# A change to a kernel

A Trainium2 kernel in Tile. Each change is traced through the code before it is run; then its result is given, and at the end why.

## The inputs

From the reference program:

~~~python
D_MODEL = 1024
BATCH = 1
SEQ = 2048
DEPTH = 2
CHUNK = 64
QBLK = 128
HEAD_DIM = 64
NORM_EPS = 1e-6
A_HEADS = 4
A_QK_WIDTH = A_HEADS * 2 * HEAD_DIM
A_VDIM = 2 * HEAD_DIM
A_WIDTH = A_HEADS * A_VDIM
B_HEADS = 8
B_WIDTH = B_HEADS * HEAD_DIM
C_HEADS = 8
C_KV_HEADS = 2
C_GROUP = C_HEADS // C_KV_HEADS
C_WIDTH = C_HEADS * HEAD_DIM
C_KV_WIDTH = C_KV_HEADS * HEAD_DIM
WINDOW = 128
WIN_CHUNKS = WINDOW // CHUNK
D_HEADS = 8
D_WIDTH = D_HEADS * HEAD_DIM
D_LEFT_CHUNKS = 8
D_BAND = (D_LEFT_CHUNKS + 1) * CHUNK
REL_MAX = 256
REL_SIZE = REL_MAX + CHUNK
EVEN_SPLITS = (A_QK_WIDTH, A_QK_WIDTH, A_WIDTH, A_WIDTH, B_WIDTH, B_WIDTH, B_WIDTH, B_WIDTH, B_HEADS)
ODD_SPLITS = (C_WIDTH, C_KV_WIDTH, C_KV_WIDTH, C_WIDTH, D_WIDTH, D_WIDTH, D_WIDTH, D_WIDTH)
P_EVEN = sum(EVEN_SPLITS)
P_ODD = sum(ODD_SPLITS)
MIX_EVEN = A_WIDTH + B_WIDTH
MIX_ODD = C_WIDTH + D_WIDTH
kernel_name = "hybrid_chunk_causal_attn_trunk"
_drawn_inputs = setup_inputs
def setup_inputs(seed: int = 0) -> dict:
    key = jax.random.key(seed)
    ne = (DEPTH + 1) // 2
    no = DEPTH // 2
    ks = jax.random.split(key, 23)
    def nrm(k, shape, s):
        return s * jax.random.normal(k, shape, jnp.float32)
    def gain(k, shape):
        return 1.0 + 0.1 * jax.random.normal(k, shape, jnp.float32)
    return {
        "x": jax.random.normal(ks[0], (BATCH, SEQ, D_MODEL), jnp.float32),
        "even_ln_g": gain(ks[1], (ne, D_MODEL)),
        "even_w_in": nrm(ks[2], (ne, D_MODEL, P_EVEN), D_MODEL ** -0.5),
        "even_w_out": nrm(ks[3], (ne, MIX_EVEN, D_MODEL), MIX_EVEN ** -0.5),
        "a_q_norm_g": gain(ks[4], (ne, HEAD_DIM)),
        "a_k_norm_g": gain(ks[5], (ne, HEAD_DIM)),
        "a_lambda_q1": nrm(ks[6], (ne, HEAD_DIM), 0.1),
        "a_lambda_k1": nrm(ks[7], (ne, HEAD_DIM), 0.1),
        "a_lambda_q2": nrm(ks[8], (ne, HEAD_DIM), 0.1),
        "a_lambda_k2": nrm(ks[9], (ne, HEAD_DIM), 0.1),
        "a_subln_g": gain(ks[10], (ne, A_VDIM)),
        "b_q_norm_g": gain(ks[11], (ne, HEAD_DIM)),
        "b_k_norm_g": gain(ks[12], (ne, HEAD_DIM)),
        "b_forget_bias": 3.0 + nrm(ks[13], (ne, B_HEADS), 0.5),
        "odd_ln_g": gain(ks[14], (no, D_MODEL)),
        "odd_w_in": nrm(ks[15], (no, D_MODEL, P_ODD), D_MODEL ** -0.5),
        "odd_w_out": nrm(ks[16], (no, MIX_ODD, D_MODEL), MIX_ODD ** -0.5),
        "c_q_norm_g": gain(ks[17], (no, HEAD_DIM)),
        "c_k_norm_g": gain(ks[18], (no, HEAD_DIM)),
        "c_sinks": nrm(ks[19], (no, C_HEADS), 0.5),
        "d_q_norm_g": gain(ks[20], (no, HEAD_DIM)),
        "d_k_norm_g": gain(ks[21], (no, HEAD_DIM)),
        "d_rel_bias": nrm(ks[22], (no, D_HEADS, REL_SIZE), 0.5),
    }
def setup_inputs(seed=0):
    import zlib
    import numpy as np
    out = dict(_drawn_inputs(seed))
    spreads = {}
    factors = {'a_lambda_q1': 6.566,
     'a_lambda_k2': 8.0,
     'b_q_norm_g': 5.909,
     'b_k_norm_g': 6.595,
     'odd_ln_g': 2.875,
     'c_q_norm_g': 6.991,
     'c_k_norm_g': 6.98,
     'c_sinks': 8.0,
     'd_q_norm_g': 8.0,
     'd_k_norm_g': 8.0,
     'd_rel_bias': 3.949}
    for name, (base, spread) in spreads.items():
        noise = np.random.default_rng([zlib.crc32(name.encode()), seed]).standard_normal(out[name].shape)
        drawn = base * np.exp(spread * noise) if base else spread * noise
        out[name] = jnp.asarray(drawn.astype(out[name].dtype))
    for name, factor in factors.items():
        out[name] = (out[name] * factor).astype(out[name].dtype)
    return out
~~~

## The kernel

This version passes the check below. Parts that the changes do not touch are left out, as marked.

~~~python
import math
from contextlib import ExitStack
import concourse.bass as bass
import concourse.tile as tile
from concourse import mybir
from concourse._compat import with_exitstack
from concourse.masks import make_identity
F32 = mybir.dt.float32
F32R = mybir.dt.float32r
F16 = mybir.dt.float16
BF16 = mybir.dt.bfloat16
I32 = mybir.dt.int32
AF = mybir.ActivationFunctionType
ALU = mybir.AluOpType
AX = mybir.AxisListType
P = 128
SEQ = 2048
DM = 1024
NT = SEQ // P
KB = DM // P
EPS = 1e-6
# ... lines 22 to 27 stand in the diff
        self.st, self.x, self.p, self.q, self.v, self.ahead = st, x, p, q, v, ahead
    def t(self):
        def run():
            for g in [self.st[k] for k in ("fink", "fin") if k in self.st]:
                for _ in g:
                    pass
        return [(0.4, run)]
def merge(streams):
    order = []
    for si, (lo, hi, pieces) in enumerate(streams):
        total = sum(c for c, _ in pieces) or 1.0
        at = 0.0
# ... lines 40 to 42 left out
    for _, _, _, f in sorted(order, key=lambda o: o[:3]):
        f()
class Trunk:
    def __init__(self, ctx, tc, t):
        self.ctx, self.tc, self.nc, self.t = ctx, tc, tc.nc, t
# ... lines 48 to 59 stand in the diff
        self.pT = pool("pT", 2, space=bass.MemoryType.PSUM)
        self.pO = pool("pO", 1, space=bass.MemoryType.PSUM)
        self.idf = self.const.tile([P, P], F32, name="idf")
        one = self.const.tile([P, 1], F32, name="one")
        nc.vector.memset(one[:], 1.0)
        nc.scalar.activation(one[:], one[:], AF.Exp)
# ... lines 66 to 72 stand in the diff
            nc.sync.dma_start(g[:], t[f"ln{i}"])
# ... lines 74 to 84 stand in the diff
    def split(self, hi, lo, src, hi_eng, lo_eng):
        nc = self.nc
        if hi_eng is nc.scalar:
            nc.scalar.activation(hi, src, AF.Copy)
        else:
# ... lines 90 to 105 stand in the diff
        g = self.const.tile([P, 64], F32, name=name)
# ... lines 107 to 185 stand in the diff
        n = nq + nk
        sq = ap.tile([P, n, 64], F32, tag="sq", name="sq", bufs=1)
        nc.scalar.activation(sq[:].rearrange("p h d -> p (h d)"), z[:, :n * 64], AF.Square)
        ssq = self.sm.tile([P, n], F32, tag="ssq", name="ssq")
        nc.vector.tensor_reduce(out=ssq[:], in_=sq[:], axis=AX.X, op=ALU.add)
# ... lines 191 to 199 left out
        hl = ap.tile([P, n, 2, 64], F32R, tag="hl", name="hl", bufs=2)
        self.split(hl[:, :, 0], hl[:, :, 1], zn, nc.vector, nc.gpsimd)
        yield
        pt = self.pT.tile([P, n, P], F32R, tag="t", name="ptq")
# ... lines 204 to 207 left out
        if nk:
            nc.scalar.activation(kdst, p32[:, nq:], AF.Copy)
        if nq:
            qT = ap.tile([P, 2, nq, P], F32R, tag="qT", name="qT", bufs=2)
            nc.scalar.activation(qT[:, 0], p32[:, :nq], AF.Copy)
# ... lines 213 to 225 stand in the diff
            for kb in range(KB):
# ... lines 227 to 237 stand in the diff
    def v_split(self, z, inv, heads):
        nc = self.nc
        nc.vector.tensor_tensor(out=z, in0=z, in1=inv[:], op=ALU.mult)
        V = self.kvp.tile([P, heads, 2, P // heads], F16, tag="V", name="V", bufs=19)
        self.split(V[:, :, 0], V[:, :, 1], z.rearrange("p (h d) -> p h d", h=heads), nc.scalar, nc.gpsimd)
        return V
    def weights_T(self, w, n, scale=PSC):
        nc, ap = self.nc, self.ap
        hl = ap.tile([P, 2048], F16, tag="ph", name="ph", bufs=3)
        nc.scalar.activation(hl[:, :n], w, AF.Copy, scale=scale)
        nc.vector.scalar_tensor_tensor(out=hl[:, n:2 * n], in0=w, scalar=scale, in1=hl[:, :n], op0=ALU.mult, op1=ALU.subtract)
        pt = ap.tile([P, 16, P], F16, tag="pt", name="pT", bufs=PTB)
        nc.sync.dma_start_transpose(out=pt[:, :2 * n // P], in_=hl[:, :2 * n])
        return pt[:, :2 * n // P].rearrange("p (a b) q -> p a b q", a=2)
# ... lines 252 to 258 stand in the diff
            o = g[:] if len(mul.shape) == 2 else g[:].rearrange("p (h d) -> p h d", h=mul.shape[1])
            nc.gpsimd.tensor_tensor(out=o, in0=o, in1=mul, op=ALU.mult)
        return g
    def qk_row(self, row_st, q, ks, slot, kb0, m, bias, scale, last=None):
# ... lines 263 to 272 left out
        def piece(i, b, n):
            if i == 0:
                state["mx"] = self.sm.tile([P, 8], F32, tag="mx", name="mx")
            if (b - kb0) // 8 >= len(row_st["rows"]):
                row_st["rows"].append((self.ap.tile([P, 1024], F32, tag="row", name="row", bufs=6), min(8, kb0 + m - b)))
            row = row_st["rows"][-1][0]
            c0 = (b - kb0) % 8 * P if kb0 == 0 else (b - kb0) * P
            ps = self.pS.tile([P, 512], F32, tag="s", name="pss")
# ... lines 281 to 284 left out
            for off, nn, bt in bias(b, n):
                c = state["ci"]
                nc.vector.tensor_tensor_reduce(
                    out=row[:, c0 + off:c0 + off + nn], in0=ps[:, off:off + nn], in1=bt, op0=ALU.add, op1=ALU.min,
                    scale=-scale, scalar=state["prev"], accum_out=state["mx"][:, c:c + 1])
# ... lines 290 to 301 left out
        rows = row_st["rows"]
        for i, (row, hm) in enumerate(rows):
# ... lines 304 to 306 left out
    def two_sums(self, st, own=True):
# ... lines 308 to 313 left out
    def heads_av(self, nh, items, r, gate, dst):
        nc, ap = self.nc, self.ap
        st = {}
        def mm(own):
            if "O" not in st:
                st["O"] = self.pO.tile([P, nh, P], F32, tag="o", name="OT")
            O = st["O"]
# ... lines 321 to 324 left out
        def end():
            O = st["O"]
            o = ap.tile([P, nh, 64], F32, tag="oT", name="oT", bufs=2)
# ... lines 328 to 337 left out
        pieces.append((0.0, end))
        return pieces
    def ktile(self, ks, tb):
# ... lines 341 to 347 stand in the diff
        def mk(tb):
            st = {}
            m = tb + 1
            def p():
                def z():
                    if "z" not in st:
                        st["z"] = self.pz.tile([P, 512], F32, tag="z", name="z")
# ... lines 355 to 366 stand in the diff
                        self.forget_gate(st, tb)
                    next(g)
                    vs.append(self.v_split(z[:, 256:384], u["inv"], 1))
                    st["gate"] = self.silu2(z[:, 384:512], self.subg[:])
# ... lines 371 to 373 left out
            def bias(b, n):
# ... lines 375 to 406 left out
            def v():
                def mm(j, n):
                    if j == 0:
                        st["O"] = self.pO.tile([P, 2, P], F32, tag="o", name="OA")
                    O = st["O"]
# ... lines 412 to 416 left out
                def end():
                    O, gate = st["O"], st["gate"]
                    sq = ap.tile([P, P], F32, tag="oT", name="oT", bufs=2)
# ... lines 420 to 424 left out
                    nc.vector.tensor_tensor(out=o[:], in0=o[:], in1=u["sc"][:], op=ALU.mult)
                    nc.scalar.activation(sq[:], o[:], AF.Square, accum_out=ss[:])
                    y = self.rstd(ss[:], 1, P, "x")
                    nc.vector.scalar_tensor_tensor(out=o[:], in0=o[:], scalar=y[:, 0:1], in1=gate[:], op0=ALU.mult, op1=ALU.mult)
                    nc.sync.dma_start(self.mix[0][tb][:, h * P:h * P + P], o[:])
                pieces = [(0.178 * min(4, m - j), lambda j=j: mm(j, min(4, m - j))) for j in range(0, m, 4)]
                pieces.append((0.0, end))
# ... lines 432 to 438 stand in the diff
        bias_t = {}
        def prep(tb):
            if kind == "B":
                if tb % 4 == 0:
                    for h in range(2):
                        b = bias_t[tb // 4, h] = self.bp.tile([P, 512], F32, tag="bias", name="biasB", bufs=9)
# ... lines 445 to 448 left out
        def mk(tb):
# ... lines 450 to 452 left out
            def p():
                def z():
                    if "z" not in st:
                        st["z"] = self.pz.tile([P, 512], F32, tag="z", name="z")
# ... lines 457 to 466 stand in the diff
                    vs.append(self.v_split(z[:, 256:384], us["inv"], 2))
                    st["gate"] = self.silu2(z[:, 384:512], us["sc"][:])
# ... lines 469 to 472 left out
            def bias(h, b, n):
# ... lines 474 to 480 left out
                db = ap.tile([P, P], F32, tag="db", name="db", bufs=2)
# ... lines 482 to 503 left out
    def relbias(self, h):
        nc = self.nc
        f = self.ap.tile([P, 640], F32, tag="row", name="flip", bufs=6)
        src = self.t["d_rel"][h:h + 1, 0:640]
        nc.sync.dma_start(f[:], bass.AP(tensor=src.tensor, offset=src.offset, ap=[[1, P], [1, 640]]))
        b = self.bp.tile([P, 640], F32, tag="biasD", name=f"biasD{h}", bufs=4)
        for i in range(2):
            ps = self.pS.tile([P, 512], F32, tag="s", name="psb")
            nc.tensor.matmul(ps[:, :320], self.anti[:], f[:, 320 * i:320 * i + 320], start=True, stop=True)
            nc.vector.tensor_copy(b[:, 320 * i:320 * i + 320], ps[:, :320])
# ... lines 514 to 520 stand in the diff
            st = {}
# ... lines 522 to 525 left out
            def p():
# ... lines 527 to 529 left out
                    return st[k]
# ... lines 531 to 537 stand in the diff
                        vs.append(self.v_split(z2[:, 128:256], us["inv"], 2))
                        next(g)
# ... lines 540 to 550 stand in the diff
                    next(g)
                    st["fin"] = g
                return pieces + self.proj(st, lambda: zf("z")[:], W, 512) + [(0.45, post)]
            def q():
                def piece(g2):
                    if g2 == 0:
                        st["row"] = ap.tile([P, 4, w], F32, tag="row", name="rowC", bufs=6)
                        st["st"] = self.sm.tile([P, 4, 3], F32, tag="stC", name="stC", bufs=3)
                    row, sst = st["row"], st["st"]
                    ps = self.pS.tile([P, 2, w], F32, tag="s", name="psC")
# ... lines 561 to 570 left out
                    for i in range(2):
                        g = 2 * g2 + i
                        hh = 4 * kv + g
                        nc.vector.tensor_tensor_reduce(
                            out=row[:, g], in0=ps[:, i], in1=self.biasC[:, off:off + w], op0=ALU.add, op1=ALU.min,
                            scale=-float(2.0 ** (-8.0 * (hh + 1) / 8)),
# ... lines 577 to 584 left out
            def v():
                def wt(g, j):
                    return lambda: st["T"][:, :, g * m + j]
                return self.heads_av(
                    4, [(g, wt(g, j), lambda j=j: vs[kb0 + j][:, kv], j == 0, j == m - 1) for g in range(4) for j in range(m)],
# ... lines 590 to 610 stand in the diff
                    res = st["res"] = self.ap.tile([P, DM], F32, tag="row", name="res", bufs=6)
                    nc.sync.dma_start(res[:], self.t["x"][tb * P:tb * P + P, :] if layer == 0 else self.x1[tb][:])
                pieces.append((0.0, load))
                for n in range(2):
                    def z(n=n):
                        if n not in st:
                            st[n] = self.pz.tile([P, 512], F32, tag="z", name="zo")
                        return st[n][:]
# ... lines 619 to 625 stand in the diff
                return pieces
            return Step(st, x, p)
        return [mk(tb) for tb in range(NT)]
    def forget(self, st):
# ... lines 630 to 637 stand in the diff
        g = self.sm.tile([16, P], F32, tag="fg", name="fg", bufs=1)
        nc.vector.tensor_reduce(out=g[:], in_=ps[0:16, 0:256].rearrange("p (a t) -> p t a", a=2), axis=AX.X, op=ALU.add)
# ... lines 640 to 646 stand in the diff
        nc.vector.scalar_tensor_tensor(out=a[:], in0=y[:], scalar=-1.0, in1=y[:], op0=ALU.mult, op1=ALU.max)
        nc.scalar.activation(a[:], a[:], AF.Exp, scale=-1.0)
        nc.scalar.activation(a[:], a[:], AF.Ln, bias=1.0)
        nc.vector.scalar_tensor_tensor(out=a[:], in0=y[:], scalar=0.0, in1=a[:], op0=ALU.min, op1=ALU.subtract)
# ... lines 651 to 655 left out
        c = self.bp.tile([8, 512], F32, tag="bias", name="fc", bufs=9)
# ... lines 657 to 660 left out
    def forget_constants(self):
        nc, t, c = self.nc, self.t, self.const
        self.ones8 = c.tile([8, 1], F32, name="ones8")
        nc.vector.memset(self.ones8[:], 1.0)
# ... lines 665 to 671 stand in the diff
        nc, t, c = self.nc, self.t, self.const
        v = self.vec = self.ap.tile([P, 912], F32, tag="row", name="vec", bufs=6)
        nc.sync.dma_start(v[:], t["vec"].broadcast_to([P, 912]))
# ... lines 675 to 677 left out
        self.bf = c.tile([P, 8], F32, name="bf")
# ... lines 679 to 700 left out
        it = self.ap.tile([P, 512], I32, tag="row", name="iot", bufs=6)
        f = self.ap.tile([P, 512], F32, tag="row", name="iof", bufs=6)
# ... lines 703 to 709 left out
    def drive(self, steps, events):
        N = len(steps)
        D, XD, TD = 2, 4, 1
        wp, wt, wq, wv = (0, 1), (0, .2), (0, .9), (.4, 1)
# ... lines 714 to 758 left out
        at = 0.0
        for i in range(-XD, N + 1):
# ... lines 761 to 767 left out
            merge([(*wp, paced(timed(get(i + D, "p"), *wp, at, w), slack)), (*wt, get(i + TD, "t")),
                   (*wq, marked(timed(get(i, "q"), *wq, at, w))), (*wv, marked(timed(get(i - 1, "v"), *wv, at, w)))])
            at += w
# ... lines 771 to 784 stand in the diff
        units = []
        def after(anchor, f):
            n = len(nc.cur_bb.bb.instructions)
            f()
            info = mybir.DependencyInfo(mybir.DependencyClass.Sync, mybir.DependencyReason.SCHED_ONLY)
            for i in nc.cur_bb.bb.instructions[n:]:
# ... lines 791 to 854 stand in the diff
        def dist0():
            self.distA = self.bp.tile([P, SEQ - P], F16, name="distA")
            self.diagA = self.bp.tile([P, 4 * P], F32, name="diagA")
            self.ndist(self.diagA[:], 3 * P, self.distA[:], SEQ - P)
            nc.vector.memset(self.diagA[0:64, 4 * P - 64:], NEG)
# ... lines 860 to 871 stand in the diff
            self.bp = stack.enter_context(tc.tile_pool(name="b1", bufs=1))
            self.biasC = self.bp.tile([P, 256], F32, name="biasC")
# ... lines 874 to 889 left out
def lay_out(inputs):
# ... lines 891 to 895 left out
    we, wo = f["even_w_in"][0], f["odd_w_in"][0]
    xT = np.ascontiguousarray(f["x"][0].reshape(NT, P, KB, P).transpose(0, 3, 2, 1).reshape(NT, P, KB * P))
    gains = lambda g: np.ascontiguousarray(g[0].reshape(KB, P).T)
    w0 = [slab(we, sum((r(g * 512 + h * 128, 128) for g in range(4)), [])) for h in range(4)]
    w0 += [slab(we, sum((r(2048 + g * 512 + j * 128, 128) for g in range(4)), [])) for j in range(4)]
    wf = np.ascontiguousarray(we[:, 4096:4104].reshape(KB, P, 8).transpose(1, 0, 2))
    wc = [slab(wo, r(kv * 256, 256) + r(768 + kv * 256, 256)) for kv in range(2)]
    wckv = slab(wo, r(512, 256))
    wd = [slab(wo, sum((r(1280 + g * 512 + j * 128, 128) for g in range(4)), [])) for j in range(4)]
# ... lines 905 to 913 left out
def kernel(**inputs):
# ... lines 915 to 921 left out
    for name, a in lay_out(inputs).items():
        a = _np.ascontiguousarray(a)
        arrays[f"in_{name}_dram"] = a
        args.append(nc.dram_tensor(f"in_{name}_dram", a.shape, _mybir.dt.from_np(a.dtype), kind="ExternalInput").ap())
    args.append(nc.dram_tensor("out_0_dram", (SEQ, DM), F32, kind="ExternalOutput").ap())
# ... lines 927 to 930 left out
~~~

## The check

Each version is built for the chip and then run in the instruction-level simulator with its race detector on. The run must end, and the outputs must be finite and agree with the reference within bounds. A version can fail by a data race, a semaphore race, a deadlock, NaN or inf, wrong values, a read of memory that it has not written, or a refusal by the build. The simulator fills memory that was never written with NaN and refuses most reads of bytes that still belong to an earlier tile. Tile gives a tile its slot at its first write; tiles of one tag take their slots in the order in which the code first writes them, while other ready work may be reordered; a deadlock over slots is found when the kernel is built.

## Change 1, to the kernel above

~~~diff
--- before.py
+++ after.py
@@ -22,6 +22,7 @@
 NEG = -1e30
 SCRATCH = 1024
 PTB = 6
+RES = frozenset([0, 1] + list(range(2, NT - 2, 2)))
 PSC = 2.0 ** 15
 class Step:
     def __init__(self, st, x, p, q=None, v=None, ahead=9):
@@ -48,12 +49,13 @@
         nc = self.nc
         pool = lambda name, bufs, **k: ctx.enter_context(tc.tile_pool(name=name, bufs=bufs, **k))
         self.const = pool("const", 1)
-        self.wp = pool("wp", 22)
+        self.wp = pool("wp", 11)
         self.xp = pool("xp", 4)
         self.kvp = pool("kvp", 1)
         self.ap = pool("ap", 1)
         self.sm = pool("sm", 6)
         self.vsc = pool("vsc", 2)
+        self.wsc = pool("wsc", 8)
         self.dram = pool("dram", 1, space=bass.MemoryType.DRAM)
         self.pz = pool("pz", 2, space=bass.MemoryType.PSUM)
         self.pS = pool("pS", 3, space=bass.MemoryType.PSUM)
@@ -66,7 +68,6 @@
         make_identity(nc, self.idf[:])
         self.idr = self.const.tile([P, P], F32R, name="idr")
         nc.vector.tensor_copy(self.idr[:], self.idf[:])
-        self.rs = [self.const.tile([P, NT], F32, name=f"rs{i}") for i in range(2)]
         self.lng = []
         for i in range(2):
             g = self.const.tile([P, KB], F32, name=f"lng{i}")
@@ -74,11 +75,14 @@
             self.lng.append(g)
         self.ones = self.const.tile([P, P], BF16, name="ones")
         nc.vector.memset(self.ones[:], 1.0)
+        self.onesf = self.const.tile([P, P], F32, name="onesf")
+        nc.vector.memset(self.onesf[:], 1.0)
         self.mhalf = self.const.tile([P, 8], F32, name="mhalf")
         nc.vector.memset(self.mhalf[:], -0.5)
         def dt_(n, s):
             return [self.dram.tile(s, F32, name=f"{n}{b}") for b in range(NT)]
-        self.xs = [[self.dram.tile([P, 2 * KB * P], F32, name=f"xs{i}_{b}") for b in range(NT)] for i in range(2)]
+        self.xs = [[self.dram.tile([P, 2 * KB * P], F16, name=f"xs{i}_{b}") for b in range(NT)] for i in range(2)]
+        self.xT = [[None] * NT for _ in range(2)]
         self.mix = [dt_("mixa", [P, DM]), dt_("mixb", [P, DM])]
         self.x1 = dt_("x1_", [P, DM])
         self.cumd = [self.dram.tile([8, 512], F32, name=f"cumd{i}") for i in range(4)]
@@ -90,16 +94,16 @@
             hi_eng.tensor_copy(hi, src)
         h = hi.bitcast(F32) if hi.dtype == F32R else hi
         lo_eng.tensor_tensor(out=lo, in0=src, in1=h, op=ALU.subtract)
-    def rstd(self, ssq, n, count, tag, out=None):
+    def rstd(self, ssq, n, count, tag, scale=1.0):
         nc = self.nc
         v = self.sm.tile([P, n], F32, tag=f"v{tag}", name="v")
-        nc.gpsimd.tensor_scalar(out=v[:], in0=ssq, scalar1=1.0 / count, scalar2=EPS, op0=ALU.mult, op1=ALU.add)
+        nc.gpsimd.tensor_scalar(out=v[:], in0=ssq, scalar1=scale ** -2 / count, scalar2=EPS * scale ** -2, op0=ALU.mult, op1=ALU.add)
         y = self.sm.tile([P, n], F32, tag=f"y{tag}", name="y")
         nc.gpsimd.tensor_tensor(out=y[:], in0=v[:], in1=self.mhalf[:, :n], op=ALU.pow)
         q = self.sm.tile([P, n], F32, tag=f"q{tag}", name="q")
         nc.vector.tensor_tensor(out=q[:], in0=y[:], in1=y[:], op=ALU.mult)
         nc.vector.scalar_tensor_tensor(out=q[:], in0=q[:], scalar=-0.5, in1=v[:], op0=ALU.mult, op1=ALU.mult)
-        nc.vector.scalar_tensor_tensor(out=y[:] if out is None else out, in0=q[:], scalar=1.5, in1=y[:], op0=ALU.add, op1=ALU.mult)
+        nc.vector.scalar_tensor_tensor(out=y[:], in0=q[:], scalar=1.5, in1=y[:], op0=ALU.add, op1=ALU.mult)
         return y
     def qk_gain(self, i, name, scale=0.125):
         v = self.vec
@@ -107,79 +111,86 @@
         self.nc.vector.scalar_tensor_tensor(out=g[:], in0=v[:, 128 * i:128 * i + 64], scalar=scale, in1=v[:, 128 * i + 64:128 * i + 128],
                                             op0=ALU.mult, op1=ALU.mult)
         return g
-    def load_w(self, src, n=512, ktag=False, lo_eng=None, gain=None, first=False):
+    def load_w(self, src, gain, n=512, ktag=False, lo_eng=None, raw=None):
         nc = self.nc
         if ktag and n == 512:
-            w = self.kvp.tile([P, 2, 512], F32R, tag="K", name="wk", bufs=5)
-            hi, lo = w[:, 0, :n], w[:, 1, :n]
+            w = self.kvp.tile([P, 2, 512], F16, tag="K", name="wk", bufs=5)
         elif n == 256:
-            if ktag:
-                w = self.bp.tile([P, 2, 256], F32R, tag="wkv", name="wkv", bufs=4)
+            w = self.bp.tile([P, 2, 256], F16, tag="wkv", name="wkv", bufs=KB)
+        else:
+            w = self.wp.tile([P, 2, 512], F16, tag="w", name="w")
+        hi, lo = w[:, 0], w[:, 1]
+        if raw is None:
+            raw = self.wp.tile([P, 512], F32, tag="wraw", name="wraw", bufs=2)[:, :n]
+            nc.sync.dma_start(raw, src)
+        if lo_eng is nc.vector:
+            nc.scalar.activation(hi, raw, AF.Copy, scale=gain)
+            nc.vector.scalar_tensor_tensor(out=lo, in0=raw, scalar=gain, in1=hi, op0=ALU.mult, op1=ALU.subtract)
+            return hi, lo
+        nc.gpsimd.tensor_scalar(out=raw, in0=raw, scalar1=gain, scalar2=1.0, op0=ALU.mult, op1=ALU.mult)
+        self.split(hi, lo, raw, nc.scalar, nc.gpsimd)
+        return hi, lo
+    def w_squares(self, ssq, raw, gain, junk):
+        self.nc.scalar.activation(junk, raw, AF.Square, scale=1.0 if gain is None else gain, accum_out=ssq)
+    def w_scale(self, ssq, gain):
+        nc = self.nc
+        n = ssq.shape[1]
+        ps = self.pT.tile([P, 8], F32, tag="t", name="psn")
+        nc.tensor.matmul(ps[:, :n], self.onesf[:], ssq, start=True, stop=True)
+        t = self.sm.tile([P, 4], F32, tag="wt", name="wt", bufs=2)
+        nc.vector.tensor_reduce(out=t[:, 0:1], in_=ps[:, :n], axis=AX.X, op=ALU.add)
+        sc = self.wsc.tile([P, 2], F32, tag="sc", name="sc")
+        gs = self.wsc.tile([P, KB], F32, tag="gs", name="gs")
+        self.powers(t[:, 1:2], t[:, 0:1], ((t[:, 2:3], -1, 204), (sc[:, 0:1], 1, 40), (sc[:, 1:2], -1, 214)))
+        if gain is None:
+            nc.vector.tensor_copy(gs[:], t[:, 2:3].broadcast_to([P, KB]))
+        else:
+            nc.vector.tensor_scalar(out=gs[:], in0=gain, scalar1=t[:, 2:3], scalar2=None, op0=ALU.mult)
+        return gs, sc
+    def powers(self, h, ssq, outs):
+        nc = self.nc
+        h = h.bitcast(I32)
+        nc.vector.tensor_scalar(out=h, in0=ssq.bitcast(I32), scalar1=24, scalar2=None, op0=ALU.logical_shift_right)
+        for o, m, b in outs:
+            o = o.bitcast(I32)
+            nc.vector.tensor_scalar(out=o, in0=h, scalar1=m, scalar2=b, op0=ALU.mult, op1=ALU.add)
+            nc.vector.tensor_scalar(out=o, in0=o, scalar1=23, scalar2=None, op0=ALU.logical_shift_left)
+    def norm_x(self, layer, tbs, rows):
+        nc, ap = self.nc, self.ap
+        n = len(rows)
+        ssq = self.sm.tile([P, n], F32, tag="xss", name="xss")
+        hls = [ap.tile([P, 2, DM], F16, tag="ph", name="xhl", bufs=3) for _ in rows]
+        for i, x in enumerate(rows):
+            nc.scalar.activation(hls[i][:, 0].bitcast(BF16), x, AF.Square, accum_out=ssq[:, i:i + 1])
+        r = self.rstd(ssq[:], n, DM, "x", scale=2.0 ** 10)
+        for i, (tb, x, hl) in enumerate(zip(tbs, rows, hls)):
+            nc.scalar.activation(hl[:, 0], x, AF.Copy, scale=r[:, i:i + 1])
+            nc.vector.scalar_tensor_tensor(out=hl[:, 1], in0=x, scalar=r[:, i:i + 1], in1=hl[:, 0], op0=ALU.mult, op1=ALU.subtract)
+            if tb in RES:
+                xt = self.xT[layer][tb] = self.xp.tile([P, 2 * KB, P], F16, tag="xr", name="xr", bufs=len(RES))
             else:
-                w = self.wp.tile([P, 2, 256], F32R, tag="w", name="wkv")
-            hi, lo = w[:, 0], w[:, 1]
-        else:
-            hi = self.wp.tile([P, 512], F32R, tag="w", name="wh")[:, :n]
-            lo = self.wp.tile([P, 512], F32R, tag="w", name="wl")[:, :n]
-        if first:
-            raw = self.bp.tile([P, 512], F32, tag="bias", name="wraw", bufs=9)[:, :n]
-        else:
-            raw = self.wp.tile([P, 512], F32, tag="wraw", name="wraw", bufs=2)[:, :n]
-        nc.sync.dma_start(raw, src)
-        if gain is not None and lo_eng is nc.vector:
-            nc.scalar.activation(hi, raw, AF.Copy, scale=gain)
-            nc.vector.scalar_tensor_tensor(out=lo, in0=raw, scalar=gain, in1=hi.bitcast(F32), op0=ALU.mult, op1=ALU.subtract)
-            return hi, lo
-        if gain is not None:
-            nc.gpsimd.tensor_scalar(out=raw, in0=raw, scalar1=gain, scalar2=1.0, op0=ALU.mult, op1=ALU.mult)
-        self.split(hi, lo, raw, nc.scalar, lo_eng or nc.gpsimd)
-        return hi, lo
-    def row_scale(self, blocks, junk, out):
-        nc = self.nc
-        n = len(blocks)
-        ssq = self.sm.tile([P, n, 2], F32, tag="xss", name="xss")
-        for i, xs in enumerate(blocks):
-            for half, x in enumerate(xs):
-                nc.scalar.activation(x if junk is None else junk, x, AF.Square, accum_out=ssq[:, i, half:half + 1])
-        nc.vector.tensor_tensor(out=ssq[:, :, 0], in0=ssq[:, :, 0], in1=ssq[:, :, 1], op=ALU.add)
-        self.rstd(ssq[:, :, 0], n, DM, "x", out)
-    def transposed(self, xs, dst):
-        nc = self.nc
-        for half, x in enumerate(xs):
-            ps = self.pT.tile([P, 4, P], F32, tag="t", name="psx")
-            for i in range(4):
-                nc.tensor.transpose(ps[:, i], x[:, P * i:P * i + P], self.idf[:])
-            xt = self.ap.tile([P, 4, 2, P], F32R, tag="pt", name="xnT", bufs=PTB)
-            self.split(xt[:, :, 0], xt[:, :, 1], ps[:], nc.scalar, nc.vector)
-            nc.sync.dma_start(dst[:, 1024 * half:1024 * half + 1024], xt[:].bitcast(F32).rearrange("p k a t -> p (k a t)"))
-    def x_tiles(self):
-        xs = [self.xp.tile([P, KB // 2, 2, P], F32R, tag="x", name="x") for _ in range(2)]
-        return [(x[:, :, 0], x[:, :, 1], x) for x in xs]
-    def load_x(self, st, src):
-        st["x"] = self.x_tiles()
-        for i, (_, _, x) in enumerate(st["x"]):
-            self.nc.sync.dma_start(x[:].bitcast(F32).rearrange("p k a t -> p (k a t)"), src[:, 1024 * i:1024 * i + 1024])
-    def split_x(self, st, src, dst, lo_eng):
-        nc = self.nc
-        st["x"] = self.x_tiles()
-        for i, (h, l, x) in enumerate(st["x"]):
-            raw = self.ap.tile([P, KB // 2, P], F32, tag="ph", name="xraw", bufs=3)
-            nc.sync.dma_start(raw[:].rearrange("p k t -> p (k t)"), src[:, 512 * i:512 * i + 512])
-            self.split(h, l, raw[:], nc.vector, lo_eng)
-            nc.sync.dma_start(dst[:, 1024 * i:1024 * i + 1024], x[:].bitcast(F32).rearrange("p k a t -> p (k a t)"))
+                xt = ap.tile([P, 2 * KB, P], F16, tag="pt", name="xt", bufs=PTB)
+            nc.sync.dma_start_transpose(out=xt[:], in_=hl[:].rearrange("p a k -> p (a k)"))
+            if tb not in RES:
+                nc.sync.dma_start(self.xs[layer][tb][:], xt[:].rearrange("p k t -> p (k t)"))
+    def load_x(self, st, layer, tb):
+        x = self.xT[layer][tb]
+        if tb not in RES:
+            x = self.xp.tile([P, 2 * KB, P], F16, tag="x", name="x", bufs=2)
+            self.nc.sync.dma_start(x[:].rearrange("p k t -> p (k t)"), self.xs[layer][tb][:])
+        st["x"] = x
     def proj(self, st, ps, w, n):
         nc = self.nc
         def piece(kb):
-            xh, xl, _ = st["x"][2 * kb // KB]
-            i = kb % (KB // 2)
+            xh, xl = st["x"][:, kb], st["x"][:, KB + kb]
             wh, wl = w[kb]
-            nc.tensor.matmul(ps(), xh[:, i, :], wh, start=(kb == 0), stop=False)
-            nc.tensor.matmul(ps(), xh[:, i, :], wl, start=False, stop=False)
-            nc.tensor.matmul(ps(), xl[:, i, :], wh, start=False, stop=(kb == KB - 1))
+            nc.tensor.matmul(ps(), xh, wh, start=(kb == 0), stop=False)
+            nc.tensor.matmul(ps(), xh, wl, start=False, stop=False)
+            nc.tensor.matmul(ps(), xl, wh, start=False, stop=(kb == KB - 1))
         return [(3 * n * 0.42e-3, lambda kb=kb: piece(kb)) for kb in range(KB)]
-    def evac(self, z, n, layer, tb):
+    def evac(self, z, n, sc):
         zs = self.ap.tile([P, 512], F32, tag="zs", name="zs", bufs=3)
-        self.nc.scalar.activation(zs[:, :n], z[:, :n], AF.Copy, scale=self.rs[layer][:, tb:tb + 1])
+        self.nc.scalar.activation(zs[:, :n], z[:, :n], AF.Copy, scale=sc[:, 0:1])
         return zs
     def qk_prep(self, st, z, nq, nk, gain, kdst, mul=None):
         nc, ap = self.nc, self.ap
@@ -213,13 +224,13 @@
             nc.scalar.activation(qT[0:64, 1], p32[64:128, :nq], AF.Copy)
             nc.scalar.activation(qT[64:128, 1], p32[0:64, :nq], AF.Copy)
             st["q"] = [qT[:, :, s] for s in range(nq)]
-    def v_scale(self, W, c, bias):
+    def v_scale(self, W, wsc, c, adj):
         nc = self.nc
         sq = []
         def square(kb):
             if not sq:
                 sq.append(self.ap.tile([P, KB, P], BF16, tag="ph", name="wsq", bufs=3))
-            w = W[kb][0][:, c:c + P].bitcast(F32)
+            w = W[kb][0][:, c:c + P]
             nc.gpsimd.tensor_tensor(out=sq[0][:, kb], in0=w, in1=w, op=ALU.mult)
         def sums():
             ps = self.pT.tile([P, P], F32, tag="t", name="psw")
@@ -227,11 +238,10 @@
                 nc.tensor.matmul(ps[:], self.ones[:], sq[0][:, kb], start=(kb == 0), stop=(kb == KB - 1))
             t = self.ap.tile([P, P], F32, tag="oT", name="vss", bufs=2)
             nc.vector.tensor_copy(t[:], ps[:])
-            h = self.ap.tile([P, P], I32, tag="oT", name="vsh", bufs=2)
-            nc.vector.tensor_scalar(out=h[:], in0=t[:].bitcast(I32), scalar1=24, scalar2=None, op0=ALU.logical_shift_right)
-            for e, m, b in ((inv, -1, 199), (sc, 1, bias - 72)):
-                nc.vector.tensor_scalar(out=e[:].bitcast(I32), in0=h[:], scalar1=m, scalar2=b, op0=ALU.mult, op1=ALU.add)
-                nc.vector.tensor_scalar(out=e[:].bitcast(I32), in0=e[:].bitcast(I32), scalar1=23, scalar2=None, op0=ALU.logical_shift_left)
+            h = self.ap.tile([P, P], F32, tag="oT", name="vsh", bufs=2)
+            self.powers(h[:], t[:], ((inv[:], -1, 189), (sc[:], 1, 65 + adj)))
+            nc.vector.tensor_scalar(out=inv[:], in0=inv[:], scalar1=wsc()[:, 1:2], scalar2=None, op0=ALU.mult)
+            nc.vector.tensor_scalar(out=sc[:], in0=sc[:], scalar1=wsc()[:, 0:1], scalar2=None, op0=ALU.mult)
         inv = self.vsc.tile([P, P], F32, tag="vi", name="inv")
         sc = self.vsc.tile([P, P], F32, tag="vo", name="vsc")
         return inv, sc, [(0.0, lambda kb=kb: square(kb)) for kb in range(KB)], [(0.5, sums)]
@@ -252,7 +262,7 @@
     def silu2(self, z, mul=None):
         nc = self.nc
         n = z.shape[1]
-        g = self.ap.tile([P, n], F32, tag="gate", name="gate", bufs=8)
+        g = self.ap.tile([P, n], F32, tag="gate", name="gate", bufs=6)
         nc.scalar.activation(g[:], z, AF.Tanh, scale=0.5)
         nc.vector.scalar_tensor_tensor(out=g[:], in0=g[:], scalar=1.0, in1=z, op0=ALU.add, op1=ALU.mult)
         if mul is not None:
@@ -341,7 +351,7 @@
         if tb % 4 == 0:
             ks.append(self.kvp.tile([P, 2, 512], F32R, tag="K", name="kT", bufs=5))
         return ks[tb // 4][:, :, (tb % 4) * P:(tb % 4) * P + P]
-    def unit_A(self, h, W, X):
+    def unit_A(self, h, W, wsc, X):
         nc, ap = self.nc, self.ap
         slope = float(2.0 ** (-8.0 * (h + 1) / 4))
         ks, vs, u = [], [], {}
@@ -355,12 +365,12 @@
                     return st["z"][:]
                 pieces = self.proj(st, z, W, 512)
                 if tb == 0:
-                    u["inv"], u["sc"], a, b = self.v_scale(W, 256, 55 + 72)
+                    u["inv"], u["sc"], a, b = self.v_scale(W, wsc, 256, 0)
                     pieces = a + pieces + b
                 if h == 0:
                     pieces.append((KB * 0.107, lambda: self.forget(st)))
                 def post():
-                    z = self.evac(st["z"], 512, 0, tb)
+                    z = self.evac(st["z"], 512, wsc())
                     kd = self.ktile(ks, tb)
                     g = self.qk_prep(st, z, 2, 2, self.gA[h], kd)
                     if h == 0:
@@ -432,7 +442,7 @@
                 return pieces
             return Step(st, lambda: X(st, tb), p, q, v)
         return [mk(tb) for tb in range(NT)]
-    def unit_BD(self, kind, u, W, X):
+    def unit_BD(self, kind, u, W, wsc, X):
         nc, ap = self.nc, self.ap
         layer = 0 if kind == "B" else 1
         ks, vs, us = [], [], {}
@@ -457,10 +467,10 @@
                     return st["z"][:]
                 pieces = self.proj(st, z, W, 512)
                 if tb == 0:
-                    us["inv"], us["sc"], a, b = self.v_scale(W, 256, 55 + 72 - 16)
+                    us["inv"], us["sc"], a, b = self.v_scale(W, wsc, 256, -16)
                     pieces = a + pieces + b
                 def post():
-                    z = self.evac(st["z"], 512, layer, tb)
+                    z = self.evac(st["z"], 512, wsc())
                     kd = self.ktile(ks, tb)
                     g = self.qk_prep(st, z, 2, 2, self.gB if kind == "B" else self.gD, kd)
                     next(g)
@@ -514,7 +524,7 @@
         nc.vector.memset(b[0:64, 576:640], NEG)
         nc.vector.memset(b[64:128, 0:64], NEG)
         return b
-    def unit_C(self, kv, W, Wkv, KV, X):
+    def unit_C(self, kv, W, wsc, Wkv, wsckv, KV, X):
         nc, ap = self.nc, self.ap
         ks, vs, us = KV
         def mk(tb):
@@ -531,7 +541,7 @@
                 pieces = []
                 if Wkv is not None:
                     def post2():
-                        z2 = self.evac(st["zk"], 256, 1, tb)
+                        z2 = self.evac(st["zk"], 256, wsckv())
                         kd = self.ktile(ks, tb)
                         g = self.qk_prep(st, z2, 0, 2, self.gC, kd)
                         next(g)
@@ -540,11 +550,11 @@
                         st["fink"] = g
                     pieces = self.proj(st, lambda: zf("zk")[:, :256], Wkv, 256)
                     if tb == 0:
-                        us["inv"], us["sc"], a, b = self.v_scale(Wkv, 128, 55 + 72 - 16)
+                        us["inv"], us["sc"], a, b = self.v_scale(Wkv, wsckv, 128, -16)
                         pieces = a + pieces + b
                     pieces.append((0.11, post2))
                 def post():
-                    z = self.evac(st["z"], 512, 1, tb)
+                    z = self.evac(st["z"], 512, wsc())
                     g = self.qk_prep(st, z, 4, 0, self.gC, None, self.islope[:, 4 * kv:4 * kv + 4])
                     next(g)
                     st["gate"] = self.silu2(z[:, 256:512], us["sc"][:, None, 64 * kv:64 * kv + 64].broadcast_to([P, 4, 64]))
@@ -590,21 +600,26 @@
                     lambda: st["st"][:, :, 1], lambda: st["gate"], self.mix[1][tb][:, 256 * kv:256 * kv + 256])
             return Step(st, lambda: X(st, tb), p, q, v)
         return [mk(tb) for tb in range(NT)]
-    def out_proj(self, layer, W, hook, done):
+    def out_proj(self, layer, W, wsc, done):
         nc = self.nc
         def mk(tb):
             st = {}
             def x():
-                hook(tb)
-                st["x"] = self.x_tiles()
-                m = self.ap.tile([P, KB, P], F32, tag="row", name="mixr", bufs=6)
-                mf = m[:].rearrange("p k t -> p (k t)")
-                nc.sync.dma_start(mf, self.mix[layer][tb][:])
-                for half, (h, l, _) in enumerate(st["x"]):
-                    ps = self.pT.tile([P, 4, P], F32, tag="t", name="psm")
-                    for i in range(4):
-                        nc.tensor.transpose(ps[:, i], m[:, 4 * half + i], self.idf[:])
-                    self.split(h, l, ps[:], nc.scalar, nc.vector)
+                ap = self.ap
+                m = ap.tile([P, DM], F32, tag="row", name="mixr", bufs=6)
+                nc.sync.dma_start(m[:], self.mix[layer][tb][:])
+                t = self.sm.tile([P, 6], F32, tag="mt", name="mt")
+                hl = ap.tile([P, 2, DM], F16, tag="ph", name="mhl", bufs=3)
+                nc.scalar.activation(hl[:, 0].bitcast(BF16), m[:], AF.Square, accum_out=t[:, 0:1])
+                inv = t[:, 2:3]
+                self.powers(t[:, 1:2], t[:, 0:1], ((inv, -1, 204), (t[:, 3:4], 1, 60)))
+                st["sc"] = t[:, 4:6]
+                for i in range(2):
+                    nc.vector.tensor_tensor(out=t[:, 4 + i:5 + i], in0=wsc[i]()[:, 0:1], in1=t[:, 3:4], op=ALU.mult)
+                nc.scalar.activation(hl[:, 0], m[:], AF.Copy, scale=inv)
+                nc.vector.scalar_tensor_tensor(out=hl[:, 1], in0=m[:], scalar=inv, in1=hl[:, 0], op0=ALU.mult, op1=ALU.subtract)
+                xt = st["x"] = ap.tile([P, 2 * KB, P], F16, tag="pt", name="xm", bufs=PTB)
+                nc.sync.dma_start_transpose(out=xt[:], in_=hl[:].rearrange("p a k -> p (a k)"))
             def p():
                 pieces = []
                 def load():
@@ -619,7 +634,7 @@
                     def add(n=n):
                         o = st["res"]
                         s = slice(512 * n, 512 * n + 512)
-                        nc.vector.tensor_tensor(out=o[:, s], in0=st[n][:], in1=o[:, s], op=ALU.add)
+                        nc.vector.scalar_tensor_tensor(out=o[:, s], in0=st[n][:], scalar=st["sc"][:, n:n + 1], in1=o[:, s], op0=ALU.mult, op1=ALU.add)
                         if n == 1:
                             done(tb, o)
                     pieces += self.proj(st, z, W[n], 512) + [(0.0, add)]
@@ -630,8 +645,8 @@
         nc = self.nc
         ps = st["f"] = self.pT.tile([P, 512], F32, tag="t", name="psf")
         for kb in range(KB):
-            x = st["x"][2 * kb // KB][2][:, kb % (KB // 2)]
-            nc.tensor.matmul(ps[0:16, 0:256], self.wf[:, kb].rearrange("p a h -> p (a h)"), x.rearrange("p a t -> p (a t)"),
+            x = st["x"][:, kb::KB]
+            nc.tensor.matmul(ps[0:16, 0:256].rearrange("p (a t) -> p a t", a=2), self.wf[:, kb].rearrange("p a h -> p (a h)"), x,
                              start=(kb == 0), stop=(kb == KB - 1))
     def forget_gate(self, st, tb):
         nc, ps = self.nc, st["f"]
@@ -640,7 +655,7 @@
         nc.tensor.transpose(ps[:, 256:272], g[:], self.idf[0:16, 0:16])
         f = self.sm.tile([P, 8], F32, tag="ff", name="ff", bufs=2)
         nc.vector.tensor_reduce(out=f[:], in_=ps[:, 256:272].rearrange("p (a h) -> p h a", a=2), axis=AX.X, op=ALU.add)
-        nc.vector.scalar_tensor_tensor(out=self.fy[:, tb], in0=f[:], scalar=self.rs[0][:, tb:tb + 1], in1=self.bf[:], op0=ALU.mult, op1=ALU.add)
+        nc.vector.scalar_tensor_tensor(out=self.fy[:, tb], in0=f[:], scalar=self.wfsc[:, 0:1], in1=self.bf[:], op0=ALU.mult, op1=ALU.add)
     def log_gates(self):
         nc, y = self.nc, self.fy
         a = self.fa = self.bp.tile([P, NT, 8], F32, tag="bias", name="fa", bufs=9)
@@ -665,7 +680,13 @@
         w = self.bp.tile([P, KB, 8], F32, tag="bias", name="wfr", bufs=9)
         nc.sync.dma_start(w[:], t["wf"])
         nc.vector.tensor_tensor(out=w[:], in0=w[:], in1=self.lng[0][:].unsqueeze(2).broadcast_to([P, KB, 8]), op=ALU.mult)
-        self.wf = c.tile([P, KB, 2, 8], F32R, name="wf")
+        ssq = self.sm.tile([P, 1], F32, tag="wss", name="wfss", bufs=2)
+        junk = self.ap.tile([P, KB * 8], F32, tag="out", name="wfj", bufs=2)
+        wf = w[:].rearrange("p k h -> p (k h)")
+        self.w_squares(ssq[:], wf, None, junk[:])
+        gs, self.wfsc = self.w_scale(ssq[:], None)
+        nc.vector.tensor_scalar(out=wf, in0=wf, scalar1=gs[:, 0:1], scalar2=None, op0=ALU.mult)
+        self.wf = c.tile([P, KB, 2, 8], F16, name="wf")
         self.split(self.wf[:, :, 0], self.wf[:, :, 1], w[:], nc.vector, nc.vector)
         self.fy = c.tile([P, NT, 8], F32, name="fy")
     def constants(self):
@@ -771,14 +792,34 @@
     def run(self):
         nc, tc, t = self.nc, self.tc, self.t
         Ws = {}
-        def want(key, kb, ktag=False, lo_eng=None, first=False):
+        scales = {}
+        def parts(key, kb):
             name, i = key
-            lst = Ws.setdefault(key, [])
             src = t["wckv"][kb] if name == "wckv" else t[name][i, kb]
-            gain = None if name[:2] == "wo" else self.lng[name != "w0"][:, kb:kb + 1]
-            lst.append(self.load_w(src, 256 if name == "wckv" else 512, ktag, lo_eng, gain, first))
+            return src, 256 if name == "wckv" else 512
+        def gains(key):
+            return None if key[0][:2] == "wo" else self.lng[key[0] != "w0"]
+        def want(key, kb, ktag=False, lo_eng=None, raw=None):
+            src, n = parts(key, kb)
+            need(key).append(self.load_w(src, scales[key][0][:, kb:kb + 1], n, ktag, lo_eng, raw))
         def need(key):
             return Ws.setdefault(key, [])
+        def scale_of(key):
+            return lambda: scales[key][1]
+        def squares(key, kb, raw=None):
+            src, n = parts(key, kb)
+            if kb == 0:
+                scales[key] = self.sm.tile([P, KB], F32, tag="wss", name="wss", bufs=2)
+            g = gains(key)
+            junk = raw
+            if raw is None:
+                raw = junk = self.wp.tile([P, 512], F32, tag="wrn", name="wrn", bufs=1)[:, :n]
+                nc.sync.dma_start(raw, src)
+            else:
+                junk = self.ap.tile([P, 512], F32, tag="zs", name="junk", bufs=3)[:, :n]
+            self.w_squares(scales[key][:, kb:kb + 1], raw, None if g is None else g[:, kb:kb + 1], junk)
+            if kb == KB - 1:
+                scales[key] = self.w_scale(scales[key][:], None if g is None else g[:])
         events = {}
         def at(step, f):
             events.setdefault(step, []).append(f)
@@ -791,64 +832,68 @@
                 if "DMA" in type(i).__name__:
                     tc.add_manual_dep(i, anchor.name, info, reason="late")
         def norm0(tbs):
-            blocks = []
+            rows = []
             for tb in tbs:
-                xs = []
-                for half in range(2):
-                    x = self.bp.tile([P, 512], F32, tag="bias", name="x0", bufs=9)
-                    nc.sync.dma_start(x[:], t["x"][tb * P:tb * P + P, 512 * half:512 * half + 512])
-                    xs.append(x[:])
-                blocks.append(xs)
-            self.row_scale(blocks, None, self.rs[0][:, tbs[0]:tbs[-1] + 1])
-        def X0(st, tb):
-            self.split_x(st, t["xT"][tb], self.xs[0][tb], nc.vector if tb < 2 else nc.gpsimd)
-        X = [lambda st, tb, i=i: self.load_x(st, self.xs[i][tb]) for i in range(2)]
+                x = self.ap.tile([P, DM], F32, tag="row", name="x0", bufs=6)
+                nc.sync.dma_start(x[:], t["x"][tb * P:tb * P + P, :])
+                rows.append(x[:])
+            self.norm_x(0, tbs, rows)
+        X = [lambda st, tb, i=i: self.load_x(st, i, tb) for i in range(2)]
         def done0(tb, o):
             nc.sync.dma_start(self.x1[tb][:], o[:])
-            xs = [o[:, :512], o[:, 512:]]
-            junk = self.ap.tile([P, 512], F32, tag="zs", name="junk", bufs=3)
-            self.transposed(xs, self.xs[1][tb])
-            self.row_scale([xs], junk[:], self.rs[1][:, tb:tb + 1])
+            self.norm_x(1, (tb,), [o[:]])
         def done1(tb, o):
             nc.sync.dma_start(t["out"][tb * P:tb * P + P, :], o[:])
         steps = []
         for u in range(4):
-            steps += self.unit_A(u, need(("w0", u)), X[0] if u else X0)
+            steps += self.unit_A(u, need(("w0", u)), scale_of(("w0", u)), X[0])
         for u in range(4):
-            steps += self.unit_BD("B", u, need(("w0", 4 + u)), X[0])
+            steps += self.unit_BD("B", u, need(("w0", 4 + u)), scale_of(("w0", 4 + u)), X[0])
         gap = [Step({}, lambda: None, None) for _ in range(2)]
         steps += gap
         s_o0 = len(steps)
-        nohook = lambda tb: None
-        steps += self.out_proj(0, [need(("wo0", 0)), need(("wo0", 1))], nohook, done0)
+        steps += self.out_proj(0, [need(("wo0", 0)), need(("wo0", 1))], [scale_of(("wo0", i)) for i in range(2)], done0)
         s_c = len(steps)
         KV = ([], [], {})
-        steps += self.unit_C(0, need(("wc", 0)), need(("wckv", 0)), KV, X[1])
-        steps += self.unit_C(1, need(("wc", 1)), None, KV, X[1])
+        steps += self.unit_C(0, need(("wc", 0)), scale_of(("wc", 0)), need(("wckv", 0)), scale_of(("wckv", 0)), KV, X[1])
+        steps += self.unit_C(1, need(("wc", 1)), scale_of(("wc", 1)), None, None, KV, X[1])
         s_d = len(steps)
         for u in range(4):
-            steps += self.unit_BD("D", u, need(("wd", u)), X[1])
+            steps += self.unit_BD("D", u, need(("wd", u)), scale_of(("wd", u)), X[1])
         steps += gap
         s_o1 = len(steps)
-        steps += self.out_proj(1, [need(("wo1", 0)), need(("wo1", 1))], nohook, done1)
+        steps += self.out_proj(1, [need(("wo1", 0)), need(("wo1", 1))], [scale_of(("wo1", i)) for i in range(2)], done1)
         def loads(first, key, start, every=1, ktag=(), lo_eng=None):
             for kb in range(KB):
                 at(first + start + kb * every, lambda kb=kb: want(key, kb, kb in ktag, lo_eng))
         at(20, self.log_gates)
         for i in range(4):
             at(22 + i, lambda i=i: self.cumulate(i))
-        for tbs, step in zip(((0,), (1,), (2, 3), (4, 5, 6, 7), (8, 9, 10, 11), (12, 13, 14, 15)), (1, 1, 2, 4, 8, 11)):
+        for tbs, step in [((1,), 0)] + [((i, i + 1), i) for i in range(2, NT, 2)]:
             at(step, lambda tbs=tbs: norm0(tbs))
+        def norms(first, key):
+            for kb in range(KB):
+                at(first + kb, lambda kb=kb: squares(key, kb))
         for u in range(1, 8):
+            norms(1 if u == 1 else 16 * (u - 1) - 5, ("w0", u))
             loads(16 * (u - 1), ("w0", u), 10 if u == 1 else 4)
+        norms(16 * 7 - 5, ("wo0", 0))
+        norms(16 * 7 + 5, ("wo0", 1))
         loads(16 * 7, ("wo0", 0), 4)
         loads(s_o0 + 1, ("wo0", 1), 0, 0, ktag=(3, 4, 5, 6, 7))
-        loads(s_c - 1, ("wckv", 0), 1, 0, ktag=(0, 1, 2, 3), lo_eng=nc.vector)
+        norms(s_o0 + 1, ("wckv", 0))
+        norms(s_o0 + 2, ("wc", 0))
+        loads(s_c - 1, ("wckv", 0), 1, 0, lo_eng=nc.vector)
         loads(s_c - 1, ("wc", 0), 1, 0, lo_eng=nc.vector)
+        norms(s_c - 5, ("wc", 1))
         loads(s_c, ("wc", 1), 4)
+        norms(s_c + 11, ("wd", 0))
         loads(s_c + 16, ("wd", 0), 4)
         for u in range(1, 4):
+            norms(s_d + 16 * (u - 1) - 5, ("wd", u))
             loads(s_d + 16 * (u - 1), ("wd", u), 4)
+        norms(s_d + 43, ("wo1", 0))
+        norms(s_d + 53, ("wo1", 1))
         loads(s_d + 48, ("wo1", 0), 4)
         loads(s_o1 + 1, ("wo1", 1), 0, 0, ktag=(3, 4, 5, 6, 7))
         stack = ExitStack()
@@ -860,12 +905,17 @@
         def open0():
             self.bp = stack.enter_context(tc.tile_pool(name="b0", bufs=1))
             dist0()
+            norm0((0,))
+            raws = []
             for kb in range(KB):
-                want(("w0", 0), kb, lo_eng=nc.vector, first=kb > 1)
-                if kb == 2:
-                    self.anchor = nc.cur_bb.bb.instructions[-1]
-                if kb == 0:
-                    steps[0].x()
+                raw = self.bp.tile([P, 512], F32, tag="bias", name="wraw", bufs=9)
+                nc.sync.dma_start(raw[:], parts(("w0", 0), kb)[0])
+                raws.append(raw)
+                squares(("w0", 0), kb, raw[:])
+            self.anchor = nc.cur_bb.bb.instructions[-1]
+            for kb in range(KB):
+                want(("w0", 0), kb, lo_eng=nc.vector, raw=raws[kb][:])
+            steps[0].x()
             self.forget_constants()
         def open1():
             stack.close()
~~~

### Trace

1. Hunks, in order.
- `RES` added. With NT=16 it is {0,1,2,4,6,8,10,12}, eight members.
- `wp` default goes from 22 to 11 buffers; `wsc` pool (8) added; `rs` dropped.
- `onesf` [P,P] F32 added; `xs` DRAM becomes F16; `xT` table added.
- `rstd` gets `scale` and loses `out`.
- `load_w` rewritten: one [P,2,512] F16 tile in "w" or "K", or [P,2,256] F16 in "wkv", plus a `raw` argument.
- `w_squares`, `w_scale`, `powers`, `norm_x` are new; `load_x`, `proj`, `evac` change. `row_scale`, `transposed`, `split_x`, `x_tiles` go.
- `v_scale` changes exponents and uses `wsc()`. Tag "gate" goes from 8 to 6.
- The units pass `wsc` through. `out_proj` loads the mix row, scales it, splits it and DMA-transposes it.
- - `forget` and `wf` move to F16; `forget_gate` takes `self.wfsc`.
- `run`: `squares`, `norms`, the `norm0` schedule and `open0` change.

2. Are the powers of two consistent? `powers` shifts right by 24, so h = floor(E/2) of ssq. In `w_scale`, `(t[:, 2:3], -1, 204)` gives 2^(77-h) and `(sc[:, 0:1], 1, 40)` gives 2^(h-87). Their product is 2^-10. `norm_x` calls `rstd(..., scale=2.0 ** 10)`: v = ssq·2^-20/1024 + EPS·2^-20, so y = 2^10/rms. The scales cancel in `evac`. The Newton step uses the same v, so it is consistent too.

3. Does F16 overflow? Worst norm: for odd E, h = 63+e/2 and norm < 2^(e/2+0.5), so norm times 2^(77-h) stays below 2^14.5, about 23170. No single weight exceeds that. For w0, ssq is about 512, h=68, scale 2^9, weights of std 1/32 become std 16. Normalised x times 2^10 would overflow only beyond 64 sigma-like units, and a row of 1024 has a largest possible ratio of 32. Low halves are near 2^-8, well above F16's subnormal step.

4. `v_scale`: W carries 2^(77-h), so its inner h2 is the old one plus 77-h. inv = 2^(62-h2) times `sc[:,1:2]` = 2^(87-h) equals 2^(72-h2old), which was `199`. sc = 2^(h2-62) times 2^(h-87) equals 2^(h2old-72), as `bias - 72` with 127 gave. The -16 variant carries over as `adj`.

5. `out_proj`: m is scaled by 2^(77-hm) and `(t[:, 3:4], 1, 60)` gives 2^(hm-67). With 2^(hw-87) the product has exponent hm+hw-154, the exact inverse of the two scalings. `add` multiplies PSUM by `st["sc"][:, n:n + 1]`, one column per W.

6. Layout of the transposed activations. `hl` "p (a k)" has 16 blocks, hi first. `dma_start_transpose` into [P,16,P] has the form of `weights_T`. `proj` reads `[:, kb]` and `[:, KB + kb]`, matching. `forget` takes `[:, kb::KB]`, that is blocks kb and kb+8, [P,2,P]; the output view (a t) matches columns 0:256 that `p (a t) -> p t a` reduces. All printed transposes issue from `nc.sync`; the Trainium skill states that only transposes on different streams corrupt each other. F16 is two bytes and the destination is SBUF.

7. Are scales set before `want` reads `scales[key][0]`? Squares take eight steps, loads follow:
- w0,1: 1..8, load 10. w0,2: 11..18, load 20. w0,7: 91..98, load 100.
- wo0,0: 107..114, load 116. wo0,1: 117..124, load 131 (s_o0=130).
- wckv 131..138 and wc0 132..139, loads at 146. wc1 141..148, load 150. wd0 157..164, load 166.
- wd1 173..180, load 182. wo1,0 221..228, load 230. wo1,1 231..238, load 245.
`out_proj` x of step 130 needs wo0,1, done by 124. At most two "wss" tiles overlap, with `bufs=2`.

8. Deadlock over slots. "w": eight per unit, three ahead, 11; `wo*,1` places five in "K" and three in "w", so 8+3 = 11 exactly. This is half of the earlier 22 for half as many tiles. "bias" in `open0`: eight raws plus `wfr` make 9 of 9, and the raws are released by `want` without any later tile of that tag. "wsc": w0/wo/wckv/wc0/wc1 never exceed eight together. "xr": layer 1's eight wait for layer 0's, last read in unit B, before `done0`.

9. "gate" at 6: made in p for step i+2, last read in v for i-1, so four steps are live. "mt": x at i+4, add at i+2, about three of six. "x" at 2: tb 13, 14, 15 are consecutive non-resident; the third waits for p(13), which depends on neither. "ph": `norm_x` writes two of three, and `wsq` holds one only while its p stream runs. "pt": xm for 130..132 overlap the tail of unit B.

10. Who writes the new names first? `xT[layer][tb]` is set in `norm_x`. `open0` runs `norm0((0,))` before `steps[0].x()`. `norm0((1,))` sits at event 0. For tb=2 the event is also at 2, so events must precede x within a trip; those drive lines are left out. Layer 1: `done0(0)` lies in p of step 130, x of step 146 much later. `hl[:, 0]` is first junk through a BF16 view and then overwritten; `ssq` and `hl` are tile accesses that Tile orders.

11. Operands: Square with `accum_out` and a [P,1] scale on ScalarE; fp32 `onesf` matmul into a [P,8] PSUM tile, read by VectorE; GpSimd touches only SBUF. PSUM pools are unchanged: 2+3+2+1 banks. `self.anchor` is now the last VectorE write of `gs`, which depends on `lng` and the raws alone among the printed lines.

12. Space: "w" falls by 22 KiB, "wrn" adds 2, `xp` goes from 16 to 40, "gate" falls by 2 at its 1 KiB width, `onesf` and small tiles add about 1. Growth is about 3 KiB per partition. The total cannot be formed from the printed lines.

13. Forecast: no fault follows from the printed lines. The riskiest new access is `load_x` for tb=2, which depends on `norm0` at the same step; `self.xT[layer][tb] = ...` in `norm_x` closes it provided events come before x. Slot pressure in "pt" and the small growth in space are the next risks. The version is expected to pass.

Verdict before the run: it passes the check (chance of passing: 72 in 100).

### Result

The version passed the check. It also gave the right result on a Trainium2 chip.

## Why change 1 passed

A near version deadlocked:

~~~text
DeadlockException: Deadlock detected!
Tile w_19078 (needed by I-19082, InstActivation from kernel.py::92) is waiting for a slot of tag 'w' (without tag= or offset=, a tile's tag is its name) of pool 'wp' (bufs=11); all of that tag's slots are held by w_16030, w_16200, w_16314, w_16435, w_16557, w_16687, w_16825, w_16970, w_18663, w_18837, w_18954.
Tile wrn_19333 (needed by I-19334, InstDMACopy from kernel.py::819) is waiting for a slot of tag 'wraw' of pool 'wp' (bufs=2); all of that tag's slots are held by wraw_19079, wraw_19204.
[cut]
~~~

From that version to this one:

~~~diff
--- before.py
+++ after.py
@@ -56,5 +56,5 @@
         self.sm = pool("sm", 6)
         self.vsc = pool("vsc", 2)
-        self.wsc = pool("wsc", 4)
+        self.wsc = pool("wsc", 8)
         self.dram = pool("dram", 1, space=bass.MemoryType.DRAM)
         self.pz = pool("pz", 2, space=bass.MemoryType.PSUM)
@@ -116,8 +116,6 @@
         if ktag and n == 512:
             w = self.kvp.tile([P, 2, 512], F16, tag="K", name="wk", bufs=5)
-        elif ktag:
-            w = self.bp.tile([P, 2, 256], F16, tag="wkv", name="wkv", bufs=4)
         elif n == 256:
-            w = self.wp.tile([P, 2, 256], F16, tag="w", name="wkv")
+            w = self.bp.tile([P, 2, 256], F16, tag="wkv", name="wkv", bufs=KB)
         else:
             w = self.wp.tile([P, 2, 512], F16, tag="w", name="w")
@@ -265,5 +263,5 @@
         nc = self.nc
         n = z.shape[1]
-        g = self.ap.tile([P, n], F32, tag="gate", name="gate", bufs=8)
+        g = self.ap.tile([P, n], F32, tag="gate", name="gate", bufs=6)
         nc.scalar.activation(g[:], z, AF.Tanh, scale=0.5)
         nc.vector.scalar_tensor_tensor(out=g[:], in0=g[:], scalar=1.0, in1=z, op0=ALU.add, op1=ALU.mult)
@@ -816,5 +814,5 @@
             junk = raw
             if raw is None:
-                raw = junk = self.wp.tile([P, 512], F32, tag="wraw", name="wrn", bufs=2)[:, :n]
+                raw = junk = self.wp.tile([P, 512], F32, tag="wrn", name="wrn", bufs=1)[:, :n]
                 nc.sync.dma_start(raw, src)
             else:
@@ -886,5 +884,5 @@
         norms(s_o0 + 1, ("wckv", 0))
         norms(s_o0 + 2, ("wc", 0))
-        loads(s_c - 1, ("wckv", 0), 1, 0, ktag=(0, 1, 2, 3), lo_eng=nc.vector)
+        loads(s_c - 1, ("wckv", 0), 1, 0, lo_eng=nc.vector)
         loads(s_c - 1, ("wc", 0), 1, 0, lo_eng=nc.vector)
         norms(s_c - 5, ("wc", 1))
~~~

The tightest place is the weight prefetch. Each unit holds eight of the 11 "w" slots, so only three tiles of the next key fit; the fourth waits for the last projection of the running unit. Until then blocked loads keep both "wraw" slots.

The near version drew the squares' buffer from that tag: `tag="wraw", name="wrn", bufs=2`. Its message shows the result: `w_19078` waits for "w", all 11 slots held; `wraw_19079` and `wraw_19204` hold "wraw"; `wrn_19333` waits behind them. The likely key is `("wo0", 1)`: its squares stand at 117..124, beside the `("wo0", 0)` loads at 116..123, and its `w_scale` is traced before unit B's last projection. That `psn` tile takes tag "t", which the later `ptq` tiles share. The rest of the circle is cut from the message, and `drive` is partly left out.

Here `tag="wrn", name="wrn", bufs=1` gives the squares a slot of their own. It needs one DMA and one in-place Square, neither waiting for a "w" slot, so the scale can be finished while loads are still blocked.

The deciding rule comes from the message and the check: a tag's slots go out in code order, so a tile queued behind a blocked one must not be needed to unblock it.

The trace in hindsight. The forecast was right. The word "alone" in step 11 overlooks `onesf`, which the matmul behind `gs` also reads. Step 8 came nearest to the fault: it counted "eight per unit, three ahead, 11", but never followed the fourth load, which sits blocked holding "wraw" while squares must still run; the separate "wrn" tag appears only as 2 KiB in step 12. Step 7 listed 117..124 beside loads at 116 without drawing that link. The pass settles space (step 12), the order of `norm0` against `load_x` (step 10) and the slot counts of steps 8 and 9. Step 10 rested on left-out `drive` lines, as it said; step 13 ranked that risk first.

To carry over. When a change adds a second streaming load beside a prefetch that can block on slots, check that the two do not share a staging tag, or else that what the new stream produces is not traced ahead of the work that frees those slots.
